# A change to a kernel

A Trainium2 kernel in raw Bass. Each change is traced through the code before it is run; then its result is given, and at the end why.

## The inputs

From the reference program:

~~~python
D_MODEL = 1024
BATCH = 1
SEQ = 1024
DEPTH = 1
HEAD_DIM = 64
A_HEADS = 8
A_KV = 2
A_REP = A_HEADS // A_KV
A_WINDOW = 128
A_BLOCK = 128
B_HEADS = 8
B_KV = 2
B_REP = B_HEADS // B_KV
CMP_LEN = 32
CMP_STRIDE = 16
CMP_HIDDEN = 256
SEL_BLOCK = 64
SEL_TOPN = 16
SEL_Q_CHUNK = 64
B_WINDOW = 512
B_WIN_BLOCK = 128
N_BUCKETS = 32
MAX_EXACT = 16
MAX_DIST = 128
TOTAL_HEADS = A_HEADS + B_HEADS
N_GROUPS = 4
EXPERTS_PER_GROUP = 8
N_EXPERTS = N_GROUPS * EXPERTS_PER_GROUP
TOP_K_IN_GROUP = 2
EXPERT_FF = 512
MOE_BLOCK = 128
RMS_EPS = 1e-5
NEG = -1e30
FORCE = 1e9
A_QW = A_HEADS * HEAD_DIM
A_KVW = A_KV * HEAD_DIM
B_QW = B_HEADS * HEAD_DIM
B_KVW = B_KV * HEAD_DIM
IN_SIZES = (A_QW, A_KVW, A_KVW, B_QW, B_KVW, B_KVW, B_KVW, B_KVW, B_KVW, B_KVW, 3 * B_HEADS, 2 * D_MODEL)
IN_COLS = sum(IN_SIZES)
kernel_name = "hybrid_swa_sink_nsa_hier_moe"
_drawn_inputs = setup_inputs
def setup_inputs(seed: int = 0) -> dict:
    key = jax.random.key(seed)
    keys = iter(jax.random.split(key, 24))
    nrm = lambda shape, scale: jax.random.normal(next(keys), shape, jnp.float32) * scale
    L = DEPTH
    return {
        "x": nrm((BATCH, SEQ, D_MODEL), 1.0),
        "rel_bias": nrm((N_BUCKETS, TOTAL_HEADS), 0.5),
        "norm_mix": 1.0 + nrm((L, D_MODEL), 0.1),
        "w_in": nrm((L, D_MODEL, IN_COLS), D_MODEL ** -0.5),
        "a_sinks": nrm((L, A_HEADS), 0.5),
        "cmp_pos_k": nrm((L, CMP_LEN, HEAD_DIM), 0.5),
        "cmp_w1_k": nrm((L, CMP_LEN * HEAD_DIM, CMP_HIDDEN), (CMP_LEN * HEAD_DIM) ** -0.5),
        "cmp_w2_k": nrm((L, CMP_HIDDEN, HEAD_DIM), CMP_HIDDEN ** -0.5),
        "cmp_pos_v": nrm((L, CMP_LEN, HEAD_DIM), 0.5),
        "cmp_w1_v": nrm((L, CMP_LEN * HEAD_DIM, CMP_HIDDEN), (CMP_LEN * HEAD_DIM) ** -0.5),
        "cmp_w2_v": nrm((L, CMP_HIDDEN, HEAD_DIM), CMP_HIDDEN ** -0.5),
        "w_br_a": nrm((L, A_QW, D_MODEL), A_QW ** -0.5),
        "w_br_b": nrm((L, B_QW, D_MODEL), B_QW ** -0.5),
        "w_out": nrm((L, D_MODEL, D_MODEL), D_MODEL ** -0.5),
        "norm_ffn": 1.0 + nrm((L, D_MODEL), 0.1),
        "w_group": nrm((L, D_MODEL, N_GROUPS), D_MODEL ** -0.5),
        "b_group": nrm((L, N_GROUPS), 0.01),
        "w_expert": nrm((L, D_MODEL, N_EXPERTS), D_MODEL ** -0.5),
        "b_expert": nrm((L, N_EXPERTS), 0.01),
        "w1": nrm((L, N_EXPERTS, D_MODEL, EXPERT_FF), D_MODEL ** -0.5),
        "w3": nrm((L, N_EXPERTS, D_MODEL, EXPERT_FF), D_MODEL ** -0.5),
        "w2": nrm((L, N_EXPERTS, EXPERT_FF, D_MODEL), EXPERT_FF ** -0.5),
        "norm_final": 1.0 + nrm((D_MODEL,), 0.1),
    }
def setup_inputs(seed=0):
    import zlib
    import numpy as np
    out = dict(_drawn_inputs(seed))
    spreads = {}
    factors = {'a_sinks': 6.97, 'b_group': 3.968, 'b_expert': 4.384}
    for name, (base, spread) in spreads.items():
        noise = np.random.default_rng([zlib.crc32(name.encode()), seed]).standard_normal(out[name].shape)
        drawn = base * np.exp(spread * noise) if base else spread * noise
        out[name] = __import__('jax').numpy.asarray(drawn.astype(out[name].dtype))
    for name, factor in factors.items():
        out[name] = (out[name] * factor).astype(out[name].dtype)
    return out
~~~

## The kernel

This version passes the check below. Parts that the changes do not touch are left out, as marked.

~~~python
from contextlib import ExitStack
import numpy as np
import concourse.bass as bass
from concourse import mybir
F32 = mybir.dt.float32
BF16 = mybir.dt.bfloat16
I32 = mybir.dt.int32
ALU = mybir.AluOpType
ACT = mybir.ActivationFunctionType
X = mybir.AxisListType.X
P = 128
SEQ = 1024
D = 1024
DH = 64
# ... lines 15 to 17 left out
NE = 32
NG = 4
EPG = NE // NG
# ... lines 21 to 28 stand in the diff
SC = DH ** -0.5
GELU_C = 0.7978845608028654
# ... lines 31 to 56 left out
def build(nc, t, out):
    ctx = ExitStack()
    def sb(name, shape, dt=F32):
        return ctx.enter_context(nc.sbuf_tensor(name, shape, dt))
    def sem(name):
        return ctx.enter_context(nc.semaphore(name))
    def scratch(name, shape, dt=F32):
        return nc.dram_tensor(name, shape, dt, kind="Internal").ap()
# ... lines 65 to 71 stand in the diff
    BA = sb("BA", [P, 25600])
    def wa(a, b, pat=None, /, **kw):
        v = WA[:, a:b]
        return v.rearrange(pat, **kw) if pat else v
    def ba(a, b, pat=None, /, **kw):
        v = BA[:, a:b]
        return v.rearrange(pat, **kw) if pat else v
    hnT = wa(0, 8192, "p (k t) -> p k t", k=KT)
# ... lines 80 to 83 left out
    no_row = wa(20480, 20992).bitcast(I32)
# ... lines 85 to 88 left out
    xt = [wa(10496 + 1024 * i, 11520 + 1024 * i) for i in range(5)] + [wa(22528, 23552), wa(23552, 24576), ba(13312, 14336)]
# ... lines 90 to 97 left out
    xs = ba(17408, 19456, "p (b n) -> p b n", b=2)
    ws = ba(19456, 25600, "p (s k n) -> p s k n", s=6, k=KT)
    pT = ba(7168, 22528, "p (s g r t) -> p s g r t", s=15, g=2, r=REP)
    PB = ba(22528, 25600, "p (b n) -> p b n", b=3)
    SLOT0 = {"S": 0, "W": 8, "A": 13}
    wout = ba(0, 8192, "p (k n) -> p k n", k=KT)
    mT = ba(8192, 16384, "p (t k n) -> p t k n", t=TT, k=KT)
# ... lines 105 to 109 left out
    ident = sb("ident", [P, P])
    tri = sb("tri", [P, P], BF16)
    ones = sb("ones", [P, P], BF16)
    winmask = sb("winmask", [P, P], BF16)
    cmpmask = sb("cmpmask", [P, TT, 64], BF16)
    gT = sb("gT", [P, KT])
# ... lines 116 to 125 left out
    eps_t = sb("eps_t", [P, 1])
    stat = sb("stat", [P, 3, TT])
    rowok = sb("rowok", [P, 1])
    mx = sb("mx", [P, 4, 8])
    ngm = sb("ngm", [P, 4, 2])
    den = sb("den", [P, 4, 8])
    esk = sb("esk", [P, 4, 2])
    rin = sb("rin", [P, 4, 8])
# ... lines 134 to 140 stand in the diff
        kz_zero bias_ps bias_vec bias_out bias_in dve_step pool_step xblk_done hid_ps gelu_act gelu_dve cmp_ps cmp_done
# ... lines 142 to 149 stand in the diff
    w_in_k = w_in.rearrange("(k p) n -> p k n", p=P)
    blocks = [("kc", BKC, BKC + 64), ("vc", BVC, BVC + 64)]
# ... lines 152 to 185 left out
    NS = len(slots)
    def slot(s):
# ... lines 188 to 193 stand in the diff
    for n, u in enumerate(units):
        spent += unit_cost(u)
# ... lines 196 to 201 left out
                tile_done_at.setdefault(n, []).append(step_no // KT - 1)
        steps_at.append(here)
# ... lines 204 to 218 stand in the diff
    fjunk = wa(16384, 17408)
    slot_at = [(wa, 0), (wa, 12288), (ba, 12288)]
    W1 = [at(o, o + 4096, "p (k n) -> p k n", k=KT) for at, o in slot_at]
    W3 = [at(o + 4096, o + 8192, "p (k n) -> p k n", k=KT) for at, o in slot_at]
    W2 = [at(o + 8192, o + 12288, "p (k n) -> p k n", k=4) for at, o in slot_at]
    NW = len(slot_at)
# ... lines 225 to 241 left out
    entry = small[:, 368:496].bitcast(I32).rearrange("p (t n) -> p t n", t=TT)
    slotx_i = small[:, 496:512].bitcast(I32).rearrange("p (t c) -> p t c", c=2)
    cnt_i = ba(5312, 5344).bitcast(I32)
    nblk_i = ba(5344, 5376).bitcast(I32)
    starts_f = ba(5376, 5376 + NE + 1)
    base32 = ba(5440, 5472)
    moved = ba(5472, 5488)
    reach, far, block_row, number = ba(5504, 5536), ba(5536, 5537), ba(5537, 5538), ba(5538, 5539)
    block_row_i = BA[0:1, 5540:5540 + P].bitcast(I32)
# ... lines 251 to 261 stand in the diff
    rbias = ba(24320, 24356)
    junk2 = ba(24576, 25600)
    wdiag = ba(24576, 25600, "p (j c n) -> p j c n", j=TT // 2, c=2)
# ... lines 265 to 271 stand in the diff
            src = t[name].rearrange(order, p=P)[bass.ds(e, 1)].rearrange("e p k n -> (e p) k n")
            sp.dma_start(dst[par][:, :, :], src).then_inc(S[f"we{3 * par + j}"], 16)
    def summed(i):
        return fin_h[:, i, :] if i % 2 else PS[:, i:i + 2, :].rearrange("p a n -> p (a n)")
    def store_out(sp, i):
        sp.wait_ge(S["comb_done"], i + 1)
# ... lines 278 to 287 left out
    def evacuate(eng, name, c, h, bank, copy):
        ps = PS[:, bank, :]
        tk = 512 * h
        if name in ("kc", "vc"):
            w = "kv".index(name[0])
            cut = 1 if h == 0 else 0
            for g in range(2):
                src = ps[DH * g:DH * g + DH, :]
# ... lines 296 to 322 left out
    def _(sp):
# ... lines 324 to 361 left out
        sp.wait_ge(S["xs_ready"], TT)
        for wi in range(2):
            gate_weights(wi)
        sp.wait_ge(S["kz_zero"], 1)
# ... lines 366 to 369 left out
        for n in range(NGT):
            dt, j, hf = n // 4, n // 2 % 2, n % 2
            sp.wait_ge(S["gate_act"], n + 1)
            sp.dma_start(gates_d[dt, :, j, 512 * hf:512 * hf + 512], gst[:, n % 2, :]).then_inc(S[f"gst{n % 2}"], 16)
# ... lines 374 to 380 stand in the diff
        for b in range(2):
            sp.wait_ge(S[f"gst{b}"], 16 * NGT // 2)
        for dt in range(KT):
# ... lines 384 to 387 left out
            for j in range(2):
                for g in range(2):
                    sp.dma_start(wbr[DH * g:DH * g + DH, b, 4 * j:4 * j + 4, :],
                                 wbr_d[j][g, :, :, P * dt:P * dt + P]).then_inc(S[f"m_in{b}"], 16)
            sp.dma_start(gin[:, b, :, :], gates_d[dt]).then_inc(S[f"m_in{b}"], 16)
            if dt == 2:
                sp.wait_ge(S["t_done"], len(groups))
# ... lines 395 to 404 stand in the diff
            if i >= 2:
                sp.wait_ge(S["h2_done"], i - 1)
# ... lines 407 to 411 left out
            if i >= 1:
                sp.wait_ge(S["h2_done"], i)
                sp.dma_start(h2_d[P * (i - 1):P * i, :], h2[:, (i - 1) % 2, :]).then_inc(S[f"h2_st{(i - 1) % 2}"], 16)
                store_normed(i - 1)
        sp.wait_ge(S["h2_done"], TT)
        sp.dma_start(h2_d[SEQ - P:SEQ, :], h2[:, (TT - 1) % 2, :]).then_inc(S[f"h2_st{(TT - 1) % 2}"], 16)
# ... lines 418 to 422 left out
        load_expert(sp, 2, 2, rows_first=True)
        sp.wait_ge(S["routed"], 1)
        def reload(e, par):
            used = sp.value_load(starts_i[0:1, bass.ds(e - NW + 1, 1)], min_val=1, max_val=MAXB)
# ... lines 427 to 441 left out
    def _(pe):
# ... lines 443 to 445 left out
        pe.wait_ge(S["const_ready"], 1)
        def turn_tokens(i):
            pe.wait_ge(S["xs_ready"], i + 1)
            if i >= 2:
                pe.wait_ge(S["hnT_done"], i - 1)
            for k in range(KT):
# ... lines 452 to 457 stand in the diff
            pe.wait_ge(S["xblk_done"], w + 1)
# ... lines 459 to 464 left out
        for j, (name, c, h) in enumerate(jobs):
            evacuated(j)
            if j in (0, 2):
                pe.wait_ge(S["hnT_done"], 4 if j == 0 else TT)
# ... lines 469 to 506 left out
        def scores(u):
# ... lines 508 to 523 left out
            if br == "A":
                for g in range(2):
                    rows = slice(DH * g, DH * g + DH)
# ... lines 527 to 532 left out
            else:
                w = 1 if br == "S" else 2
                for a in range(0, n, 512):
                    e = min(n, a + 512)
                    for g in range(2):
                        rows, bank = slice(DH * g, DH * g + DH), 2 * ((u + g) % 2) + a // 512
# ... lines 539 to 542 left out
        def turn(u):
            i, br, h, kbs = units[u]
            pe.wait_ge(S["scaled"], u + 1)
            for n in range(first_group[u], first_group[u + 1]):
                if n >= 2:
                    pe.wait_ge(S["evac_act" if n % 2 == 0 else "evac_dve"], n // 2)
                for m, (g, kb) in enumerate(groups[n][1]):
                    if br == "A":
                        src = PB[:, u % 3, P * (len(kbs) * g + kb):P * (len(kbs) * g + kb) + P]
                    elif br == "C":
                        src = pc[:, 2 * kb:2 * kb + 2, :]
                    else:
                        src = PB[:, u % 3, P * kb:P * kb + P]
                    mm = pe.transpose(PS[:, 4 + n % 2, P * m:P * m + P], src, ident[:, :])
                mm.then_inc(S["t_done"], 1)
        def values(i, br):
# ... lines 559 to 569 left out
            else:
                bank, w = 7, "ASW".index(br)
# ... lines 572 to 653 left out
        for i in range(TT):
            if i >= 2:
                pe.wait_ge(S["h2_done"], i - 1)
# ... lines 657 to 663 left out
                router(i - 1)
# ... lines 665 to 685 stand in the diff
        pe.wait_ge(S["x_blk"], 16)
        turn_rows()
# ... lines 688 to 727 stand in the diff
            i = 2 * j
            pe.wait_ge(S[f"fin_in{i}"], 16)
            for n in range(2):
                cols = slice(512 * n, 512 * n + 512)
                pe.matmul(PS[:, 2 * j + n, :], ident[:, :], fin_h[:, i, cols], start=True, stop=False)
# ... lines 733 to 737 left out
            mm.then_inc(S["fin_ps"], 1)
    @block.scalar
# ... lines 740 to 746 stand in the diff
            act.wait_ge(S["act_step"], i + 1)
            nc.scalar.activation(stat[:, 1, i:i + 1], stat[:, 0, i:i + 1], ACT.Sqrt, bias=eps_t[:, :],
                                 scale=1.0 / D).then_inc(S["std_done"], 1)
        for j, (name, c, h) in enumerate(jobs):
# ... lines 751 to 755 left out
            if j in (15, 23):
                w = 0 if j == 15 else 1
                act.wait_ge(S["gelu_arg"], w + 1)
# ... lines 759 to 769 left out
        def exponential(n):
# ... lines 771 to 784 left out
            else:
                src = PS[:, s0:s0 + 2, :].rearrange("p a n -> p (a n)")[:, 0:nk]
# ... lines 787 to 819 left out
        for i in range(TT + 1):
# ... lines 821 to 827 left out
            if i < TT:
                act.wait_ge(S["h2_done"], i + 1)
                nc.scalar.activation(junk2[:, :], h2[:, i % 2, :], ACT.Square,
                                     accum_out=stat[:, 0, i:i + 1]).then_inc(S["act_step"], 1)
                act.wait_ge(S["act_step"], TT + i + 1)
# ... lines 833 to 864 stand in the diff
                act.wait_ge(S["comb_sum"], i // 2 + 1)
            else:
                act.wait_ge(S["fin_ps"], i // 2 + 1)
            nc.scalar.activation(fjunk[:, :], summed(i), ACT.Square,
                                 accum_out=stat[:, 0, i:i + 1]).then_inc(S["act_step"], 1)
            act.wait_ge(S["act_step"], 2 * TT + i + 1)
            nc.scalar.activation(stat[:, 1, i:i + 1], stat[:, 0, i:i + 1], ACT.Sqrt, bias=eps_t[:, :],
                                 scale=1.0 / D).then_inc(S["comb_std"], 1)
    @block.vector
    def _(dve):
        steps = [0]
        def step(ins):
            steps[0] += 1
# ... lines 878 to 897 stand in the diff
            dve.tensor_tensor(xblk[:, :, :, :], src, pos[:, w, :].unsqueeze(2).unsqueeze(3).to_broadcast([P, 16, 2, NB]),
                              ALU.add).then_inc(S["xblk_done"], 1)
# ... lines 900 to 910 left out
                dve.tensor_scalar(nsink[:, :, :], sinks[:, :, :], -1.0, None, ALU.mult).then_inc(S["nsink_done"], 1)
# ... lines 912 to 925 left out
                dve.tensor_tensor(gel[:, 0, :], gel[:, 0, :], gel[:, 2, :], ALU.mult).then_inc(S["gelu_arg"], 1)
# ... lines 927 to 1032 left out
        def choose(m):
# ... lines 1034 to 1042 left out
            dve.tensor_tensor(assign[:, NE * m:NE * m + NE], onehot[:, m, 0, :], onehot[:, m, 1, :], ALU.add) \
                .then_inc(S["assigned"], 1)
            step(dve.tensor_tensor(hit[:, m:m + 1], onehot[:, m, 0, 0:1], onehot[:, m, 1, 0:1], ALU.add))
        def place(m):
            dve.wait_ge(S["route_ps"], m + 1)
            step(dve.tensor_tensor(row32, next_row, PS[:, 7, 0:NE], ALU.add))
            dve.tensor_scalar(sel[:, m, :], sel_no, row32[:, 0:1], hit[:, m:m + 1], ALU.is_equal, ALU.mult) \
                .then_inc(S["sel_done"], 1)
            step(dve.tensor_tensor(next_row, next_row, PS[:, 7, NE:2 * NE], ALU.add))
# ... lines 1052 to 1058 stand in the diff
        dve.wait_ge(S["wr_ready"], 1)
        dve.wait_ge(S["tables"], 1)
        for i in range(TT + 1):
# ... lines 1062 to 1066 left out
            if i < TT:
# ... lines 1068 to 1073 left out
                src = PS[:, 2 * (i % 2):2 * (i % 2) + 2, :].rearrange("p a n -> p (a n)")
                dve.scalar_tensor_tensor(h2[:, i % 2, :], src, 0.5, xr[:, i % 2, :], ALU.mult, ALU.add) \
                    .then_inc(S["h2_done"], 1)
                dve.wait_ge(S["h2_std"], i + 1)
                dve.wait_ge(S["h2_done"], i + 1)
                step(dve.reciprocal(stat[:, 2, i:i + 1], stat[:, 1, i:i + 1]))
                dve.scalar_tensor_tensor(mT[:, i, :, :], h2[:, i % 2, :].rearrange("p (n k) -> p k n", k=KT),
                                         stat[:, 2, i:i + 1], gff.rearrange("p (n k) -> p k n", k=KT),
                                         ALU.mult, ALU.mult).then_inc(S["hn2_done"], 1)
# ... lines 1083 to 1090 stand in the diff
            dst = starts_f[:, 1:NE + 1] if k == 4 else sums[1 - k % 2][:, 16:48]
            step(dve.tensor_tensor(dst, src[:, 16:48], src[:, 16 - far_by:48 - far_by], ALU.add))
        step(dve.tensor_copy(starts_i[:, :], starts_f[:, :]))
        dve.sem_inc(S["routed"], 1)
        step(dve.tensor_tensor(G4[3][:, :, :], lgs[:, :, 0:NG], top[:, 0, :].unsqueeze(2).to_broadcast([P, TT, NG]), ALU.subtract))
        dve.tensor_tensor(G8[4], top[:, 2, :], top[:, 1, :], ALU.subtract).then_inc(S["route_arg"], 1)
# ... lines 1097 to 1099 left out
        dve.scalar_tensor_tensor(block_row, number, float(SLOTS), far, ALU.mult, ALU.add).then_inc(S["row_col"], 1)
        dve.wait_ge(S["row_ps"], 1)
        dve.tensor_copy(block_row_i, PS[0:1, 6, 0:P]).then_inc(S["row_tab"], 1)
# ... lines 1103 to 1106 left out
        dve.tensor_tensor(slots_i[:, :, :].rearrange("p c t -> p t c"), moved.rearrange("p (t c) -> p t c", c=2), slot_f,
                          ALU.add).then_inc(S["slots_done"], 1)
        dve.wait_ge(S["route_exp"], 1)
        step(dve.tensor_reduce(G8[6], G4[4][:, :, :], X, ALU.add))
        step(dve.scalar_tensor_tensor(G8[7], G8[5], 1.0, G8[6], ALU.add, ALU.mult))
        step(dve.reciprocal(tokw[:, 0, :], G8[7]))
        step(dve.tensor_tensor(tokw[:, 1, :], tokw[:, 0, :], G8[5], ALU.mult))
        for j in range(TT // 2):
# ... lines 1115 to 1134 stand in the diff
                return
            dve.wait_ge(S[f"fin_in{i}"], 16)
# ... lines 1137 to 1139 left out
            dve.scalar_tensor_tensor(fin_h[:, i, :], fin_y[:, i, 1, :], tokw[:, 1, i:i + 1], fin_h[:, i, :],
                                     ALU.mult, ALU.add).then_inc(S["comb_sum"], 1)
        for n in range(TT + 1):
# ... lines 1143 to 1147 left out
            dve.wait_ge(S["comb_std"], i + 1)
            step(dve.reciprocal(stat[:, 2, i:i + 1], stat[:, 1, i:i + 1]))
            dve.scalar_tensor_tensor(fin_h[:, i, :], summed(i), stat[:, 2, i:i + 1], gfin[:, :],
                                     ALU.mult, ALU.mult).then_inc(S["comb_done"], 1)
    @block.gpsimd
    def _(pool):
        steps = [0]
        def step(ins):
            steps[0] += 1
# ... lines 1157 to 1164 stand in the diff
        step(g.memset(rowok[:, :], 1.0))
        step(g.memset(cmpmask[:, :, :], 0.0))
        step(g.affine_select(out=ident[:, :], in_=ident[:, :], compare_op=ALU.not_equal, fill=1.0, base=0,
                             pattern=[[-1, P]], channel_multiplier=1))
        pool.sem_inc(S["const_ready"], 1)
        for dst, src in SMALL:
# ... lines 1171 to 1177 stand in the diff
        step(g.affine_select(out=winmask[:, :], in_=winmask[:, :], compare_op=ALU.is_gt, fill=8 * NEG, base=0,
                        pattern=[[1, P]], channel_multiplier=-1))
        step(g.affine_select(out=rowok[:, :], in_=rowok[:, :], compare_op=ALU.is_ge, fill=0.0, base=-31,
                        pattern=[[0, 1]], channel_multiplier=1))
        g.affine_select(out=cmpmask[:, :, :], in_=cmpmask[:, :, :], compare_op=ALU.is_ge, fill=8 * NEG, base=-31,
                        pattern=[[P, TT], [-16, 64]], channel_multiplier=1).then_inc(S["masks_ready"], 1)
# ... lines 1184 to 1200 left out
        pool.dma_start(gff_k, t["norm_ffn"].rearrange("(k p) -> p k", p=P),
                       allow_slow_non_contiguous=True).then_inc(S["wr_in"], 16)
        pool.dma_start(wr[:, :, 0:NG], t["w_group"].rearrange("(k p) n -> p k n", p=P)).then_inc(S["wr_in"], 16)
        pool.dma_start(wr[:, :, NG:NG + NE], t["w_expert"].rearrange("(k p) n -> p k n", p=P)).then_inc(S["wr_in"], 16)
        pool.dma_start(rbias[:, 0:NG], t["b_group"].partition_broadcast(P)).then_inc(S["wr_in"], 16)
        pool.dma_start(rbias[:, NG:NG + NE], t["b_expert"].partition_broadcast(P)).then_inc(S["wr_in"], 16)
        step(g.iota(rev4, [[-1, NG]], base=NG, channel_multiplier=0, allow_small_or_imprecise_dtypes=True))
# ... lines 1208 to 1221 stand in the diff
            .then_inc(S["wr_ready"], 1)
        def scatter_ids(i):
            pool.wait_ge(S["slotx_done"], i + 1)
            for c in range(2):
                g.indirect_dma_start(ids_d[:, :], bass.IndirectOffsetOnAxis(ap=slotx_i[:, i, c:c + 1], axis=0),
                                     entry[:, i, :], None).then_inc(S["scattered"], 16)
        pool.wait_ge(S["zero_done"], 16 * (ZPARTS + 1))
        for i in range(TT - 2):
            scatter_ids(i)
# ... lines 1231 to 1259 stand in the diff
            for c in range(2):
                g.indirect_dma_start(fin_y[:, i, c, :], None, rows_d[0:MAXB * SLOTS, :],
                                     bass.IndirectOffsetOnAxis(ap=slots_i[:, c, i:i + 1], axis=0)).then_inc(S[f"g_in{i}"], 16)
# ... lines 1263 to 1273 left out
    arrays.update(bucket_hot=hot, distance_mask=mask)
# ... lines 1275 to 1282 left out
~~~

## The check

Each version is built for the chip and then run in the instruction-level simulator with its race detector on. The run must end, and the outputs must be finite and agree with the reference within bounds. A version can fail by a data race, a semaphore race, a deadlock, NaN or inf, wrong values, a read of memory that it has not written, or a refusal by the build. The simulator fills memory that was never written with NaN and refuses most reads of bytes that still belong to an earlier tile. The race detector takes semaphore waits and drains, with what follows from them, as order. Queue order serves between TensorE's matmuls and transposes, except in the row-tile case below; on another engine it does not order a compute instruction's write after an earlier compute instruction's read, whatever the distance. It also counts as data races, when nothing orders them, two engines on one PSUM bank and 32-partition quadrant, reads included; two matmuls from different row tiles of one tiling mode into one bank and quadrant; and two Pool instructions in which different Q7 cores both read or both write the same 16 partitions, the cores being counted from each operand's start partition. A wait on an engine's compute instruction covers its earlier compute instructions. Most reads of SBUF or PSUM bytes last written under another tensor's name are refused, padding included.

## Change 1, to the kernel above

~~~diff
--- before.py
+++ after.py
@@ -21,8 +21,9 @@
 FF = 512
 TT = SEQ // P
 KT = D // P
-SLOTS = 64
-MAXB = NE + 2 * SEQ // SLOTS
+SLOTS = 32
+MAXB = 2 * NE + 2 * SEQ // SLOTS - 2
+FIRST = 2 * SLOTS
 ENTRY = 16
 EPS = 1e-5
 NEG = -1e30
@@ -65,7 +66,7 @@
     rvec_d = scratch("rvec_d", (16, P, RV))
     h2_d = scratch("h2_d", (SEQ, D))
     rows_d = scratch("rows_d", (MAXB * SLOTS, D))
-    hn_d = scratch("hn_d", (2 * SEQ, D // 2))
+    hn_d = scratch("hn_d", (SEQ, D))
     ids_d = scratch("ids_d", ((NE + 1) * SEQ, ENTRY), I32)
     gates_d = scratch("gates_d", (KT, P, 2, SEQ))
     WA = sb("WA", [P, 24576])
@@ -134,7 +135,7 @@
     slots_i = sb("slots_i", [P, 2, TT], I32)
     tokw = sb("tokw", [P, 2, TT])
     starts_i = sb("starts_i", [P, NE + 1], I32)
-    ids = sb("ids", [P, 2], I32)
+    ids = sb("ids", [P, 4], I32)
     PS = ctx.enter_context(nc.psum_tensor("PS", [P, 8, 512], F32))
     names = """small_in gT_in x_in0 x_in1 x_in2 x_in3 x_in4 x_in5 x_in6 x_in7 const_ready std_done xs_ready xT_ps hnT_done
         w_in0 w_in1 w_in2 w_in3 w_in4 w_in5 vg_in w1_in0 w1_in1 proj_ps proj_act proj_dve
@@ -142,8 +143,8 @@
         s_ready front exp_done back scaled t_done evac_act evac_dve pv_done o_evac
         m_in0 m_in1 merge_ps gate_act merge_dve wout_in gff_in xr_in0 xr_in1 out_ps h2_done h2_std
         hn2_done h2T_ps h2T_done log_ps log_done zero_done routed scattered hn_st ids_in rows_due row_col row_ps row_tab ids_held slotx_done slots_done wr_in
-        we0 we1 we2 we3 we4 we5 we6 we7 we8 x_blk x_tr xT_evac mm1 mm3 tanh_done hid_done hT_ps hT_done y_ps y_evac y_st
-        g_in0 g_in1 fin_in0 fin_in1 fin_in2 fin_in3 fin_in4 fin_in5 fin_in6 fin_in7 g_in2 g_in3 g_in4 g_in5 g_in6 g_in7 comb_std comb_done out_st0 out_st1 act_step h2_st0 h2_st1 gate_in gw_in0 gw_in1 gst0 gst1 hu_done loop_left gelu_arg tanh_gates nsink_done comb_sum gfin_in assigned wdiag_done fin_ps wr_ready sel_done first_ps first_ids route_arg route_exp route_ps masks_ready tables y_free""".split()
+        we0 we1 we2 we3 we4 we5 we6 we7 we8 x_blk x_tr xT_evac mm13 tanh_done hid_done hT_ps hT_done y_ps y_evac y_st
+        g_in0 g_in1 fin_in0 fin_in1 fin_in2 fin_in3 fin_in4 fin_in5 fin_in6 fin_in7 g_in2 g_in3 g_in4 g_in5 g_in6 g_in7 comb_std comb_done out_st0 out_st1 act_step h2_st0 h2_st1 gate_in gw_in0 gw_in1 gst0 gst1 hu_done loop_left gelu_arg tanh_gates nsink_done comb_sum gfin_in assigned wdiag_done fin_ps eps_ready wr_ready sel_done first_ps first_ids route_arg route_exp route_ps masks_ready tables y_free""".split()
     S = {n: sem(n) for n in names}
     block = ctx.enter_context(nc.Block())
     w_in = t["w_in"]
@@ -188,6 +189,7 @@
         return slots[s] if 0 <= s < NS else []
     NGT = 4 * KT
     ZPARTS = 8
+    ZROWS = MAXB * SLOTS * D // (512 * P)
     steps_at, tile_done_at = [], {}
     whole = sum(unit_cost(u) for u in units[:-4])
     spent, step_no = 0.0, 0
@@ -204,15 +206,15 @@
     assert step_no == NGT * KT
     def groups_before(n, parity):
         return (n + 1 - parity) // 2
-    xin = ba(8192, 8704)
-    xT = ba(9216, 9728, "p (k n) -> p k n", k=KT)
-    xT_out = xT.rearrange("p (h c) n -> p c h n", h=2)
-    xT_ps = PS[:, 7, :].rearrange("p (c h n) -> p c h n", c=4, h=2)
-    th = ba(9728, 9984)
-    hu = ba(9984, 10240)
-    hv = ba(10240, 10496)
-    hT = ba(10496, 10752, "p (j n) -> p j n", j=2)
-    ysb = ba(10752, 11264)
+    xin = BA[0:SLOTS, 8192:9216]
+    xT = ba(9216, 9472, "p (k n) -> p k n", k=KT)
+    xT_ps = PS[:, 7, 0:KT * SLOTS].rearrange("p (k n) -> p k n", k=KT)
+    th = BA[0:FIRST, 9728:9984]
+    hu = BA[FIRST:2 * FIRST, 9984:10240]
+    hv = BA[0:FIRST, 10240:10496]
+    hT = ba(10496, 10624, "p (j n) -> p j n", j=2)
+    hT_ps = PS[:, 2, 0:2 * FIRST].rearrange("p (j n) -> p j n", j=2)
+    ysb = BA[0:SLOTS, 10752:11776]
     fin_h = ba(12288, 20480, "p (t n) -> p t n", t=TT)
     fin_y = wa(0, 16384, "p (t k n) -> p t k n", t=TT, k=2)
     gfin = ba(20480, 21504)
@@ -251,11 +253,11 @@
     spread = ba(640, 1152, "p (j n) -> p j n", n=NE)
     assign = sb("assign", [P, 2 * P], BF16)
     gates_flat = gates[:, :, :].rearrange("p t n -> p (t n)")
-    sel_no = gates_flat[:, 0:SLOTS]
+    sel_no = gates_flat[:, 0:FIRST]
     hit = gates_flat[:, 64:72]
     gff_k = gates_flat[:, 72:80]
-    tok_f = gates_flat[:, 80:112].rearrange("p (h m c) -> p h m c", h=2, c=2)
-    tok = winmask[:, 0:32].rearrange("p (h m c) -> p h m c", h=2, c=2)
+    tok_f = gates_flat[:, 80:96].rearrange("p (m c) -> p m c", c=2)
+    tok = winmask[:, 0:16].rearrange("p (m c) -> p m c", c=2)
     sel = cmpmask[:, :, :]
     sums = [gates_flat[:, 96:144], gates_flat[:, 144:192]]
     wr = ba(23552, 24320, "p (k n) -> p k n", k=KT)
@@ -265,7 +267,7 @@
     def load_expert(sp, e, par, used=None, rows_first=False):
         for j, (name, dst, k) in enumerate((("w1", W1, KT), ("w3", W3, KT), ("w2", W2, 4))):
             if used is not None:
-                sp.wait_ge(S[("mm1", "mm3", "y_ps")[j]], used)
+                sp.wait_ge(S[("mm13", "mm13", "y_ps")[j]], used)
             if rows_first and j == 1:
                 sp.wait_ge(S["x_blk"], 16)
             order = "e (k p) n -> e p k n" if name == "w2" else "e (p k) n -> e p k n"
@@ -374,7 +376,7 @@
             if hf == 1 and n // 2 + 2 < 2 * KT:
                 gate_weights(n // 2 + 2)
             if n < ZPARTS:
-                a, e = MAXB * n // ZPARTS, MAXB * (n + 1) // ZPARTS
+                a, e = ZROWS * n // ZPARTS, ZROWS * (n + 1) // ZPARTS
                 sp.dma_start(rows_z[:, a:e, :], no_row.bitcast(F32).unsqueeze(1).to_broadcast([P, e - a, 512])) \
                     .then_inc(S["zero_done"], 16)
         wbr_d = [t[n].rearrange("(g r d) n -> g d r n", g=2, r=REP) for n in ("w_br_a", "w_br_b")]
@@ -395,10 +397,9 @@
                 sp.wait_ge(S["pv_done"], len(pv_order))
                 sp.dma_start(wout[:, :, :], t["w_out"].rearrange("(k p) n -> p k n", p=P)).then_inc(S["wout_in"], 16)
                 sp.dma_start(gff, t["norm_ffn"].partition_broadcast(P)).then_inc(S["gff_in"], 16)
-        hn_rows = hn_d.rearrange("(t h) n -> t (h n)", h=2)
         def store_normed(i):
             sp.wait_ge(S["hn2_done"], i + 1)
-            sp.dma_start(hn_rows[P * i:P * i + P, :], mT[:, i, :, :].rearrange("p k n -> p (k n)")) \
+            sp.dma_start(hn_d[P * i:P * i + P, :], mT[:, i, :, :].rearrange("p k n -> p (k n)")) \
                 .then_inc(S["hn_st"], 16)
         sp.wait_ge(S["merge_ps"], 2 * KT)
         for i in range(TT):
@@ -452,6 +453,8 @@
                 mm = pe.transpose(PS[:, 4 + 2 * (i % 2) + k // 4, P * (k % 4):P * (k % 4) + P],
                                   xs[:, i % 2, P * k:P * k + P], ident[:, :])
             mm.then_inc(S["xT_ps"], 1)
+        for _ in range(14):
+            pe.transpose(PS[:, 0, 0:P], ident[:, :], ident[:, :])
         for i in range(4):
             turn_tokens(i)
         def hidden(w):
@@ -665,21 +668,27 @@
             project(i, 1, range(KT // 2, KT)).then_inc(S["out_ps"], 1)
         def first_rows(m):
             pe.wait_ge(S["sel_done"], m + 1)
-            for h in range(2):
-                mm = pe.matmul(PS[DH * h:DH * h + DH, 0, 0:2], sel[:, m, :], tok[:, h, m, :],
-                               start=(m == 0), stop=(m == TT - 1), skip_group_check=True)
-            return mm
+            return pe.matmul(PS[0:FIRST, 0, 0:2], sel[:, m, :], tok[:, m, :],
+                             start=(m == 0), stop=(m == TT - 1), skip_group_check=True)
+        def keep_busy(count):
+            for _ in range(count):
+                pe.transpose(PS[:, 1, 0:P], ident[:, :], ident[:, :])
+        pe.wait_ge(S["h2_done"], TT - 1)
+        keep_busy(8)
         turn_summed(TT - 1)
         rank(TT - 2)
+        keep_busy(5)
         router(TT - 1)
-        pe.wait_ge(S["h2_done"], TT - 1)
         for m in range(TT - 1):
             first_rows(m)
+        keep_busy(24)
         rank(TT - 1)
         first_rows(TT - 1).then_inc(S["first_ps"], 1)
+        pe.wait_ge(S["h2_done"], TT)
+        keep_busy(10)
         def turn_rows():
-            for c in range(4):
-                mm = pe.transpose(PS[:, 7, P * c:P * c + P], xin[:, P * c:P * c + P], ident[:, :])
+            for k in range(KT):
+                mm = pe.transpose(xT_ps[:, k, :], xin[:, P * k:P * k + P], ident[0:SLOTS, 0:SLOTS])
             mm.then_inc(S["x_tr"], 1)
         pe.sem_inc(S["x_tr"], 1)
         pe.wait_ge(S["slotx_done"], TT)
@@ -688,40 +697,54 @@
         pe.wait_ge(S["row_col"], 1)
         pe.transpose(PS[0:1, 6, 0:P], block_row, ident[:, :]).then_inc(S["row_ps"], 1)
         pe.wait_ge(S["routed"], 1)
-        def expert(e, nth, par):
-            lo = pe.value_load(starts_i[0:1, bass.ds(e, 1)], min_val=0, max_val=MAXB)
-            hi = pe.value_load(starts_i[0:1, bass.ds(e + 1, 1)], min_val=1, max_val=MAXB)
-            landed = pe.snap(nth * 16)
-            with pe.Fori(lo, hi) as b:
-                rows_in = pe.snap(b * 16 + 32)
-                pe.wait_ge(S["xT_evac"], b + 1)
-                for bank, w in ((0, W1), (1, W3)):
-                    pe.wait_ge(S[f"we{3 * par + bank}"], landed)
-                    for k in range(KT):
-                        for h in range(2):
-                            mm = pe.matmul(PS[DH * h:DH * h + DH, bank, 0:256], xT[:, k, :],
-                                           w[par][:, k, 256 * h:256 * h + 256], start=(k == 0), stop=(k == KT - 1))
-                    mm.then_inc(S["mm1" if bank == 0 else "mm3"], 1)
-                halves = [pe.snap(b * 2 + 1), pe.snap(b * 2 + 2)]
-                pe.wait_ge(S["x_blk"], rows_in)
-                turn_rows()
-                for j in range(2):
-                    pe.wait_ge(S["hid_done"], halves[j])
-                    pe.transpose(PS[:, 2 + 2 * j, 0:P], hv[:, P * j:P * j + P], ident[:, :]).then_inc(S["hT_ps"], 1)
-                pe.wait_ge(S[f"we{3 * par + 2}"], landed)
-                for j in range(2):
-                    pe.wait_ge(S["hT_done"], halves[j])
-                    for h in range(2):
-                        for n in range(2):
-                            mm = pe.matmul(PS[DH * n:DH * n + DH, 3, :], hT[:, j, SLOTS * h:SLOTS * h + SLOTS],
-                                           W2[par][:, 2 * h + j, 512 * n:512 * n + 512],
-                                           start=(j == 0 and h == 0), stop=(j == 1 and h == 1))
-                mm.then_inc(S["y_ps"], 1)
-        with pe.Fori(0, NE // NW) as e3:
+        def hidden_sums(b, par, landed):
+            pe.wait_ge(S["xT_evac"], pe.snap(b + 1))
+            for n in range(2):
+                pe.wait_ge(S[f"we{3 * par + n}"], landed)
+            for k in range(KT):
+                for q in range(4):
+                    w = (W1, W3)[q // 2][par]
+                    mm = pe.matmul(PS[SLOTS * q:SLOTS * q + SLOTS, 0, 0:256], xT[:, k, :],
+                                   w[:, k, 256 * (q % 2):256 * (q % 2) + 256], start=(k == 0), stop=(k == KT - 1))
+            mm.then_inc(S["mm13"], 1)
+            pe.wait_ge(S["x_blk"], pe.snap(b * 16 + 32))
+            turn_rows()
+        def put_out(n_done, par, landed):
+            pe.wait_ge(S["hT_done"], n_done)
+            pe.wait_ge(S["y_evac"], n_done)
+            pe.wait_ge(S[f"we{3 * par + 2}"], landed)
+            for j in range(2):
+                for h in range(2):
+                    for n in range(4):
+                        mm = pe.matmul(PS[SLOTS * n:SLOTS * n + SLOTS, 3, 0:256], hT[:, j, SLOTS * h:SLOTS * h + SLOTS],
+                                       W2[par][:, 2 * h + j, 256 * n:256 * n + 256],
+                                       start=(j == 0 and h == 0), stop=(j == 1 and h == 1))
+            mm.then_inc(S["y_ps"], 1)
+        def turn_hidden(b):
+            pe.wait_ge(S["hid_done"], pe.snap(b + 1))
+            for j in range(2):
+                mm = pe.transpose(hT_ps[:, j, :], hv[:, P * j:P * j + P], ident[0:FIRST, 0:FIRST])
+            mm.then_inc(S["hT_ps"], 1)
+        def expert(e, par, landed, landed_before):
+            lo = pe.value_load(starts_i[0:1, bass.ds(e, 1)], min_val=0, max_val=MAXB - 2)
+            hi = pe.value_load(starts_i[0:1, bass.ds(e + 1, 1)], min_val=2, max_val=MAXB)
+            hidden_sums(lo, par, landed)
+            if landed_before is not None:
+                put_out(lo, (par - 1) % NW, landed_before)
+            turn_hidden(lo)
+            with pe.Fori(lo + 1, hi) as b:
+                hidden_sums(b, par, landed)
+                put_out(b, par, landed)
+                turn_hidden(b)
+        for e in range(NW):
+            expert(e, e, 16, None if e == 0 else 16)
+        with pe.Fori(1, NE // NW) as e3:
             for par in range(NW):
-                expert(e3 * NW + par, e3 + 1, par)
+                expert(e3 * NW + par, par, pe.snap(e3 * 16 + 16), pe.snap(e3 * 16 if par == 0 else e3 * 16 + 16))
         for e in range(NE - NE % NW, NE):
-            expert(e, e // NW + 1, e % NW)
+            expert(e, e % NW, 16 * (e // NW + 1), 16 * ((e - 1) // NW + 1))
+        total = pe.value_load(starts_i[0:1, NE:NE + 1], min_val=2 * NE, max_val=MAXB)
+        put_out(total, (NE - 1) % NW, 16 * ((NE - 1) // NW + 1))
         pe.wait_ge(S["loop_left"], 1)
         pe.wait_ge(S["wdiag_done"], TT)
         for j in range(TT // 2):
@@ -740,7 +763,8 @@
     def _(act):
         act.dma_start(gT[:, :], t["norm_mix"].rearrange("(k p) -> p k", p=P), allow_slow_non_contiguous=True) \
             .then_inc(S["gT_in"], 16)
-        act.wait_ge(S["const_ready"], 1)
+        act.wait_ge(S["eps_ready"], 1)
+        nc.scalar.activation(esk[:, 0, 0:1], eps_t[:, :], ACT.Sqrt)
         for i in range(TT):
             act.wait_ge(S[f"x_in{i}"], 16)
             nc.scalar.activation(xsq, xt[i], ACT.Square, accum_out=stat[:, 0, i:i + 1]).then_inc(S["act_step"], 1)
@@ -833,32 +857,35 @@
                 nc.scalar.activation(stat[:, 1, i:i + 1], stat[:, 0, i:i + 1], ACT.Sqrt, bias=eps_t[:, :],
                                      scale=1.0 / D).then_inc(S["h2_std"], 1)
         act.wait_ge(S["x_tr"], 2)
-        nc.scalar.copy(xT_out, xT_ps).then_inc(S["xT_evac"], 1)
+        nc.scalar.copy(xT, xT_ps).then_inc(S["xT_evac"], 1)
         act.wait_ge(S["route_arg"], 1)
         nc.scalar.activation(G4[4][:, :, :], G4[3][:, :, :], ACT.Exp)
         nc.scalar.activation(G8[5][:, :], G8[4][:, :], ACT.Exp).then_inc(S["route_exp"], 1)
         act.wait_ge(S["routed"], 1)
-        total = act.value_load(starts_i[0:1, NE:NE + 1], min_val=NE, max_val=MAXB)
+        total = act.value_load(starts_i[0:1, NE:NE + 1], min_val=2 * NE, max_val=MAXB)
+        act.sem_inc(S["y_evac"], 1)
         def gate_and_rows(b):
-            act.wait_ge(S["mm1"], b + 1)
-            nc.scalar.activation(th[:, :], PS[:, 0, 0:256], ACT.Tanh, scale=0.5).then_inc(S["tanh_done"], 1)
+            act.wait_ge(S["mm13"], b + 1)
+            nc.scalar.activation(th, PS[0:FIRST, 0, 0:256], ACT.Tanh, scale=0.5).then_inc(S["tanh_done"], 1)
             act.wait_ge(S["x_tr"], b + 3)
-            act.wait_ge(S["mm3"], b + 1)
-            nc.scalar.copy(xT_out, xT_ps).then_inc(S["xT_evac"], 1)
+            nc.scalar.copy(xT, xT_ps).then_inc(S["xT_evac"], 1)
         def put_rows(b):
             act.wait_ge(S["y_ps"], b + 1)
-            nc.scalar.copy(ysb[:, :], PS[:, 3, :]).then_inc(S["y_evac"], 1)
-            act.wait_ge(S["y_evac"], b + 1)
-            for n in range(2):
-                act.dma_start(rows_d[bass.ds(b * SLOTS, SLOTS), 512 * n:512 * n + 512],
-                              ysb[DH * n:DH * n + DH, :]).then_inc(S["y_st"], 16)
+            for n in range(4):
+                y = nc.scalar.copy(ysb[:, 256 * n:256 * n + 256], PS[SLOTS * n:SLOTS * n + SLOTS, 3, 0:256])
+            y.then_inc(S["y_evac"], 1)
+            act.wait_ge(S["y_evac"], b + 2)
+            act.dma_start(rows_d[bass.ds(b * SLOTS, SLOTS), :], ysb).then_inc(S["y_st"], 16)
         gate_and_rows(0)
+        gate_and_rows(1)
         put_rows(0)
-        with act.Fori(1, total) as b:
+        with act.Fori(2, total) as b:
             gate_and_rows(b)
-            act.wait_ge(S["y_st"], act.snap(b * 32))
-            put_rows(b)
-        act.wait_ge(S["y_st"], act.snap(total * 32))
+            act.wait_ge(S["y_st"], act.snap(b * 16 - 16))
+            put_rows(act.snap(b - 1))
+        act.wait_ge(S["y_st"], act.snap(total * 16 - 16))
+        put_rows(act.snap(total - 1))
+        act.wait_ge(S["y_st"], act.snap(total * 16))
         act.sem_inc(S["loop_left"], 1)
         for i in range(TT):
             if i % 2:
@@ -878,20 +905,27 @@
             ins.then_inc(S["dve_step"], 1)
             dve.wait_ge(S["dve_step"], steps[0])
         dve.wait_ge(S["gT_in"], 16)
-        for i in range(TT + 1):
-            if i < TT:
-                dve.wait_ge(S["std_done"], i + 1)
-                step(dve.reciprocal(stat[:, 2, i:i + 1], stat[:, 1, i:i + 1]))
-                if i >= 2:
-                    dve.wait_ge(S["xT_ps"], i - 1)
-                dve.tensor_scalar(xs[:, i % 2, :], xt[i], stat[:, 2, i:i + 1], None, ALU.mult) \
-                    .then_inc(S["xs_ready"], 1)
+        def scale_tokens(i):
+            dve.wait_ge(S["std_done"], i + 1)
+            step(dve.reciprocal(stat[:, 2, i:i + 1], stat[:, 1, i:i + 1]))
+            if i >= 2:
+                dve.wait_ge(S["xT_ps"], i - 1)
+            dve.tensor_scalar(xs[:, i % 2, :], xt[i], stat[:, 2, i:i + 1], None, ALU.mult).then_inc(S["xs_ready"], 1)
+        def take_tokens(m):
+            dve.wait_ge(S["xT_ps"], m + 1)
+            src = PS[:, 4 + 2 * (m % 2):6 + 2 * (m % 2), :].rearrange("p a (k n) -> p (a k) n", n=P)
+            dve.tensor_tensor(hnT[:, :, P * m:P * m + P], src, gT[:, :].unsqueeze(2).to_broadcast([P, KT, P]),
+                              ALU.mult).then_inc(S["hnT_done"], 1)
+        for i in range(4):
+            scale_tokens(i)
             if i >= 1:
-                m = i - 1
-                dve.wait_ge(S["xT_ps"], m + 1)
-                src = PS[:, 4 + 2 * (m % 2):6 + 2 * (m % 2), :].rearrange("p a (k n) -> p (a k) n", n=P)
-                dve.tensor_tensor(hnT[:, :, P * m:P * m + P], src, gT[:, :].unsqueeze(2).to_broadcast([P, KT, P]),
-                                  ALU.mult).then_inc(S["hnT_done"], 1)
+                take_tokens(i - 1)
+        take_tokens(3)
+        for i in range(4, TT):
+            scale_tokens(i)
+            if i >= 5:
+                take_tokens(i - 1)
+        take_tokens(TT - 1)
         def blocks_plus_pos(w):
             b = c2[:, w, 0, 0:1]
             src = bass.AP(b.tensor, b.offset, [list(b.ap[0]), [2, 16], [SEQ, 2], [16, NB]])
@@ -1052,7 +1086,10 @@
             step(dve.tensor_tensor(pick, onehot[:, m, :, :], row32.unsqueeze(1).to_broadcast([P, 2, NE]), ALU.mult))
             if m == TT - 1:
                 dve.wait_ge(S["first_ps"], 1)
-                dve.tensor_scalar(ids[:, 1:2], PS[:, 0, 0:1], PS[:, 0, 1:2], None, ALU.add).then_inc(S["first_ids"], 1)
+                for n in range(2):
+                    rows = slice(SLOTS * n, SLOTS * n + SLOTS)
+                    dve.tensor_scalar(ids[0:SLOTS, 2 + n:3 + n], PS[rows, 0, 0:1], PS[rows, 0, 1:2], None, ALU.add) \
+                        .then_inc(S["first_ids"], 1)
             step(dve.tensor_reduce(slot_f[:, m, :], pick, X, ALU.add))
             dve.tensor_copy(slotx_i[:, m, :], slot_f[:, m, :]).then_inc(S["slotx_done"], 1)
         dve.wait_ge(S["gff_in"], 16)
@@ -1083,8 +1120,8 @@
         place(TT - 1)
         dve.wait_ge(S["tables"], 2)
         step(dve.scalar_tensor_tensor(cnt_i, next_row, float(SLOTS - 1), first_row, ALU.add, ALU.subtract))
-        step(dve.tensor_scalar(nblk_i, cnt_i, 6, None, ALU.arith_shift_right))
-        step(dve.tensor_scalar(sums[0][:, 16:48], nblk_i, 1, None, ALU.max))
+        step(dve.tensor_scalar(nblk_i, cnt_i, 5, None, ALU.arith_shift_right))
+        step(dve.tensor_scalar(sums[0][:, 16:48], nblk_i, 2, None, ALU.max))
         step(dve.memset(starts_f[:, 0:1], 0.0))
         for k in range(5):
             src, far_by = sums[k % 2], 2 ** k
@@ -1115,20 +1152,16 @@
             for c in range(2):
                 dve.tensor_scalar(wdiag[:, j, c, :], ident[:, :], tokw[:, c, 2 * j:2 * j + 1], None, ALU.mult) \
                     .then_inc(S["wdiag_done"], 1)
-        total = dve.value_load(starts_i[0:1, NE:NE + 1], min_val=NE, max_val=MAXB)
+        total = dve.value_load(starts_i[0:1, NE:NE + 1], min_val=2 * NE, max_val=MAXB)
         with dve.Fori(0, total) as b:
+            dve.wait_ge(S["mm13"], b + 1)
             dve.wait_ge(S["tanh_done"], b + 1)
-            dve.scalar_tensor_tensor(hu[:, :], th[:, :], 1.0, PS[:, 0, 0:256], ALU.add, ALU.mult).then_inc(S["hu_done"], 1)
+            dve.scalar_tensor_tensor(hu, th, 1.0, PS[0:FIRST, 0, 0:256], ALU.add, ALU.mult).then_inc(S["hu_done"], 1)
             dve.wait_ge(S["hu_done"], b + 1)
-            dve.wait_ge(S["mm3"], b + 1)
-            halves = [dve.snap(b * 2 + 1), dve.snap(b * 2 + 2)]
-            for j in range(2):
-                part = slice(P * j, P * j + P)
-                dve.scalar_tensor_tensor(hv[:, part], hu[:, part], 0.5, PS[:, 1, part], ALU.mult, ALU.mult) \
-                    .then_inc(S["hid_done"], 1)
-            for j in range(2):
-                dve.wait_ge(S["hT_ps"], halves[j])
-                dve.tensor_copy(hT[:, j, :], PS[:, 2 + 2 * j, 0:P]).then_inc(S["hT_done"], 1)
+            dve.scalar_tensor_tensor(hv, hu, 0.5, PS[FIRST:2 * FIRST, 0, 0:256], ALU.mult, ALU.mult) \
+                .then_inc(S["hid_done"], 1)
+            dve.wait_ge(S["hT_ps"], b + 1)
+            dve.tensor_copy(hT, hT_ps).then_inc(S["hT_done"], 1)
         dve.wait_ge(S["gfin_in"], 16)
         def add_rows(i):
             if i % 2 == 0:
@@ -1157,8 +1190,8 @@
             ins.then_inc(S["pool_step"], 1)
             pool.wait_ge(S["pool_step"], steps[0])
         g = nc.gpsimd
+        g.memset(eps_t[:, :], EPS).then_inc(S["eps_ready"], 1)
         step(g.memset(ident[:, :], 0.0))
-        step(g.memset(eps_t[:, :], EPS))
         step(g.memset(ones[:, :], 1.0))
         step(g.memset(tri[:, :], 1.0))
         step(g.memset(winmask[:, :], 0.0))
@@ -1171,7 +1204,7 @@
             pool.dma_start(dst, src, allow_slow_non_contiguous=True).then_inc(S["small_in"], 16)
         step(g.memset(kcz[:, :], 0.0))
         step(g.memset(vcz[:, :], 0.0))
-        g.memset(no_row, 2 * SEQ).then_inc(S["kz_zero"], 1)
+        g.memset(no_row, SEQ).then_inc(S["kz_zero"], 1)
         pool.wait_ge(S["kz_zero"], 1)
         step(g.affine_select(out=tri[:, :], in_=tri[:, :], compare_op=ALU.is_gt, fill=0.0, base=0,
                         pattern=[[1, P]], channel_multiplier=-1))
@@ -1208,14 +1241,13 @@
         step(g.iota(rev32, [[-1, NE]], base=NE, channel_multiplier=0, allow_small_or_imprecise_dtypes=True))
         step(g.iota(first_row, [[SEQ, NE]], base=0, channel_multiplier=0, allow_small_or_imprecise_dtypes=True))
         step(g.iota(next_row, [[SEQ, NE]], base=0, channel_multiplier=0, allow_small_or_imprecise_dtypes=True))
-        step(g.iota(sel_no, [[1, SLOTS]], base=0, channel_multiplier=0, allow_small_or_imprecise_dtypes=True))
-        step(g.iota(tok_f[:, :, :, 0], [[1, 2], [0, TT]], base=0, channel_multiplier=2, allow_small_or_imprecise_dtypes=True))
-        step(g.iota(tok_f[:, :, :, 1], [[0, 2], [2 * P, TT]], base=0, channel_multiplier=0,
-                    allow_small_or_imprecise_dtypes=True))
+        step(g.iota(sel_no, [[1, FIRST]], base=0, channel_multiplier=0, allow_small_or_imprecise_dtypes=True))
+        step(g.iota(tok_f[:, :, 0], [[0, TT]], base=0, channel_multiplier=1, allow_small_or_imprecise_dtypes=True))
+        step(g.iota(tok_f[:, :, 1], [[P, TT]], base=0, channel_multiplier=0, allow_small_or_imprecise_dtypes=True))
         step(g.tensor_copy(tok, tok_f))
         for buf in sums:
             step(g.memset(buf[:, 0:16], 0.0))
-        g.iota(entry, [[2 * P, TT], [1, ENTRY]], base=0, channel_multiplier=2).then_inc(S["tables"], 1)
+        g.iota(entry, [[P, TT], [0, ENTRY]], base=0, channel_multiplier=1).then_inc(S["tables"], 1)
         pool.wait_ge(S["tables"], 1)
         pool.wait_ge(S["wr_in"], 80)
         g.tensor_tensor(wr[:, :, 0:NG + NE], wr[:, :, 0:NG + NE], gff_k.unsqueeze(2).to_broadcast([P, KT, NG + NE]), ALU.mult) \
@@ -1231,29 +1263,33 @@
         pool.wait_ge(S["out_ps"], TT)
         g.iota(number, [[0, 1]], base=0, channel_multiplier=1, allow_small_or_imprecise_dtypes=True).then_inc(S["tables"], 1)
         scatter_ids(TT - 2)
-        pool.wait_ge(S["first_ids"], 1)
+        pool.wait_ge(S["first_ids"], 2)
         pool.wait_ge(S["hn_st"], 16 * TT)
-        g.indirect_dma_start(xin[:, :], None, hn_d[:, :], bass.IndirectOffsetOnAxis(ap=ids[:, 1:2], axis=0)) \
+        g.indirect_dma_start(xin, None, hn_d[:, :], bass.IndirectOffsetOnAxis(ap=ids[0:SLOTS, 2:3], axis=0)) \
             .then_inc(S["x_blk"], 16)
         scatter_ids(TT - 1)
+        pool.wait_ge(S["x_tr"], 2)
+        g.indirect_dma_start(xin, None, hn_d[:, :], bass.IndirectOffsetOnAxis(ap=ids[0:SLOTS, 3:4], axis=0)) \
+            .then_inc(S["x_blk"], 16)
         pool.wait_ge(S["scattered"], 16 * 2 * TT)
         def load_ids(row):
-            for n in range(2):
-                pool.dma_start(ids[SLOTS * n:SLOTS * n + SLOTS, 0:1], ids_d[bass.ds(row, SLOTS), n:n + 1],
-                               allow_slow_non_contiguous=True).then_inc(S["ids_in"], 16)
+            pool.dma_start(ids[0:SLOTS, 0:1], ids_d[bass.ds(row, SLOTS), 0:1],
+                           allow_slow_non_contiguous=True).then_inc(S["ids_in"], 16)
         pool.wait_ge(S["row_tab"], 1)
-        load_ids(pool.value_load(block_row_i[0:1, 1:2], min_val=0, max_val=NE * SEQ))
-        total = pool.value_load(starts_i[0:1, NE:NE + 1], min_val=NE, max_val=MAXB)
-        with pool.Fori(1, total + 1) as b:
-            pool.wait_ge(S["ids_in"], pool.snap(b * 32))
+        load_ids(pool.value_load(block_row_i[0:1, 2:3], min_val=0, max_val=NE * SEQ))
+        total = pool.value_load(starts_i[0:1, NE:NE + 1], min_val=2 * NE, max_val=MAXB)
+        pool.wait_ge(S["ids_in"], 16)
+        g.tensor_copy(ids[0:SLOTS, 1:2], ids[0:SLOTS, 0:1]).then_inc(S["ids_held"], 1)
+        with pool.Fori(2, total + 1) as b:
+            pool.wait_ge(S["ids_held"], pool.snap(b - 1))
+            load_ids(pool.value_load(block_row_i[0:1, bass.ds(b + 1, 1)], min_val=0, max_val=NE * SEQ))
             pool.wait_ge(S["x_tr"], pool.snap(b + 1))
             pool.sem_inc(S["rows_due"], 1)
-            g.tensor_copy(ids[:, 1:2], ids[:, 0:1]).then_inc(S["ids_held"], 1)
-            pool.wait_ge(S["ids_held"], b)
+            g.indirect_dma_start(xin, None, hn_d[:, :], bass.IndirectOffsetOnAxis(ap=ids[0:SLOTS, 1:2], axis=0),
+                                 bounds_check=SEQ - 1, oob_is_err=False).then_inc(S["x_blk"], 16)
+            pool.wait_ge(S["ids_in"], pool.snap(b * 16))
             pool.sem_inc(S["rows_due"], 1)
-            g.indirect_dma_start(xin[:, :], None, hn_d[:, :], bass.IndirectOffsetOnAxis(ap=ids[:, 1:2], axis=0),
-                                 bounds_check=2 * SEQ - 1, oob_is_err=False).then_inc(S["x_blk"], 16)
-            load_ids(pool.value_load(block_row_i[0:1, bass.ds(b + 1, 1)], min_val=0, max_val=NE * SEQ))
+            g.tensor_copy(ids[0:SLOTS, 1:2], ids[0:SLOTS, 0:1]).then_inc(S["ids_held"], 1)
         pool.wait_ge(S["slots_done"], 1)
         pool.wait_ge(S["loop_left"], 1)
         for i in range(TT):
~~~

### Trace

1. Hunks in order.
- `SLOTS` 64→32, `MAXB` = 64+64−2 = 126, `FIRST` = 64.
- `hn_d` becomes (1024, 1024); `ids` becomes [128, 4].
- `mm1`/`mm3` merge into `mm13`; `eps_ready` is new; `ZROWS` = 126·32·1024/65536 = 63.
- New views: `xin` [32,1024], `xT` [128,8,32], `xT_ps` bank 7, `th`/`hv` partitions 0–63, `hu` partitions 64–127, `hT`, `hT_ps` bank 2, `ysb` [32,1024].
- `tok_f`, `tok` reshaped; `sel_no` now sliced by `FIRST`.
- `load_expert` waits on `mm13`; the zero fill uses `ZROWS`; `store_normed` writes `hn_d`.
- PE: 14 filler transposes into bank 0, `keep_busy` into bank 1, new `first_rows` and `turn_rows`; the expert loop is split into `hidden_sums`, `put_out`, `turn_hidden`.
- ACT: `eps_ready` wait, Sqrt into `esk`, seeded `y_evac`, `put_rows` one block late.
- DVE: token order, two first-id columns, shift 5, max 2, new block loop.
- Pool: `eps_t` first, `no_row`, iotas, two first gathers, reordered gather loop.

2. Sizes. The sum of max(2, ⌈c/32⌉) with expert 0 holding 64 rows or fewer: each expert costs at most 2 + (c−33)/32 rounded up, so the total stays under 126. Pool reads `block_row_i` up to index total+1 ≤ 127, inside P = 128. The old constant agrees with the `ZROWS` formula: 64·64·1024/65536 = 64 = old `MAXB`. `ysb` ends at 11776, below W slot 2 at 12288; `xin` ends at 9216 where `xT` starts.

3. Start-up. ACT drops the `const_ready` wait; it reads `eps_t`, covered by `eps_ready`. The write to `esk[:, 0, 0:1]` has no increment, but later waits on `act_step` cover it. The fillers in bank 0 follow the `const_ready` wait and precede the projection matmuls on the same queue; the Trainium skill, PSUM — Partial Sum Buffer, states that matmuls start and finish in program order. DVE reordering: `take_tokens(3)` needs `xT_ps` ≥ 4, supplied by `turn_tokens(3)` after `xs_ready` 4 and `hnT_done` 2. No cycle arises.

4. Does `keep_busy` in bank 1 collide with DVE? DVE reads banks 0–1 for even i and 2–3 for odd i. The last even tile is 6, whose read increments `h2_done` to 7 = TT−1, and `pe.wait_ge(S["h2_done"], TT - 1)` now precedes `keep_busy(8)`. Tile 7 uses banks 2–3. The first-id read touches bank 0 only. `turn_summed`, `rank` and `router` are left out.

5. First ids. `PS[rows, 0, 0:1]` with pointer scalar `PS[rows, 0, 1:2]`: one tensor input from PSUM, rows 0–31 and 32–63, written by `first_rows` into `PS[0:64]`. Unused slots sum to 0, a valid row. Pool waits `first_ids` ≥ 2. The second gather overwrites `xin` after `x_tr` ≥ 2, the first `turn_rows`. `hidden_sums(0)` overwrites bank 0 after `routed`, which DVE raises behind `step` waits.

6. PE and ACT counts. `hidden_sums(0)` waits `xT_evac` 1, `x_blk` 32, and raises `x_tr` to 3; `gate_and_rows(0)` waits `x_tr` 3. Block b: `x_blk` 16b+32, `x_tr` b+3. Pool trip b=2 waits `x_tr` 3 and gathers block 2, giving 48, the value `hidden_sums(1)` needs. Last trip b=total gives 16(total+1) = 16(total−1)+32.
- `xT` overwritten after `mm13` b+1; bank 7 overwritten after `xT_evac` b+1.
- Bank 0 in `hidden_sums(b)`: ACT's tanh is covered by `xT_evac`; DVE's reads by `hid_done` b in `turn_hidden(b−1)`.
- Bank 0 ACT against DVE: DVE waits `tanh_done`.
- Bank 2 in `turn_hidden(b)`: `put_out(b)` waited `hT_done` b. `hT` rewritten after `hT_ps` b+1, which follows `put_out(b)` on PE.
- Bank 3: `put_out(n)` waits `y_evac` n; seed 1 plus copies of blocks 0..n−2 gives n. `put_rows(0)` waits 2.
- `ysb`: trip 2 waits `y_st` 16, the final call 16(total−1). One DMA in flight.
All four column tiles start at 0, 32, 64, 96 in separate quadrants, each with its own `start`.

7. Row tiles. `turn_rows` uses rows 0–31 and `turn_hidden` rows 0–63, all at row position 0, in banks 7 and 2. No two row tiles share a bank among these transposes.

8. DVE operands. `hu` (partitions 64–127) takes `th` from SBUF 0–63 and PSUM 0–63; `hv` takes `hu` and PSUM 64–127. Each has one SBUF input, so the two-quadrant hang condition is not met. W1 halves sit in quadrants 0, 1 and W3 halves in 2, 3, so `hu` row r pairs with W3 row 64+r. After the transpose `hT[:, j, 32h:32h+32]` holds ff 256h+128j+p, matching `W2[:, 2h+j]`. `th` rewrite: `mm13` b+2 follows `hid_done` b+1. `hu` rewrite follows the `hT_ps` wait.

9. Weight reload. With `used` = end block of the old expert, `y_ps` reaches `used` at `put_out(lo)` of the next expert, which needs only `we` of slots already loaded. `landed_before` for e3=1, par=0 is 16 for slot 2; e=30 gives 16·10 for slot 2, e=31 gives 176 for slot 0. The loop around `reload` is left out.

10. Pool loop, `ids[:,0:1]`. Trip b waits `ids_held` b−1 before `load_ids` rewrites it. The copy reads it after `ids_in` 16b: preload 16, trip 2 gives 32. Closed by those two waits. Trip 2's gather reads `ids[:,1:2]` after `ids_held` 1.

11. Pool loop, `ids[0:32, 1:2]`: is the copy ordered after the gather that reads it? Trip b runs: gather (`x_blk`), `wait_ge(ids_in, 16b)`, `sem_inc(rows_due)`, `g.tensor_copy(ids[0:SLOTS, 1:2], ids[0:SLOTS, 0:1])`.
- The gather's only completion signal is `x_blk`, and Pool does not wait on it.
- `ids_in` counts `load_ids`, issued before the gather, so it says nothing of the gather. The Trainium skill, DMA: Bandwidth & Descriptors, states that the completion semaphore is the ordering an author has and that a shared queue is no substitute.
- The `x_tr` wait b+1 = 3 stands before the gather; it implies `x_blk` 32, the two first gathers, not 48.
- In the old loop the copy followed `x_tr` ≥ b+1, raised by a `turn_rows` that had waited for the previous gather on `x_blk`. The move to the end of the trip loses that chain.
- `sem_inc(rows_due)` is an increment, not a wait or drain; whether anything waits on it is in lines left out, and it cannot hold Pool back.
The check takes waits and drains, with what follows from them, as order, and Pool's queue puts no compute instruction's write after an earlier DMA's read. So in trip 2 the copy's write is unordered against the gather's read of its offsets.

12. Remaining places. `entry` column 0 holds the token id p+128t; `no_row` = 1024 is skipped by `bounds_check=SEQ - 1`, leaving earlier `xin` rows. `tok` values up to 896 are exact in bf16. `tok_f` ends at 96 where `sums[0]` begins.

13. Weighing. Counts, banks and operands close. The write-after-read on `ids[0:32, 1:2]` occurs on the first loop trip on every schedule, since total ≥ 64. A build refusal of the partition-shifted copies or the 32-row transposes would come earlier, but no printed line shows one. The residual chance of a pass lies in the detector placing the offset read at issue. The forecast is a data race.

Verdict before the run: it fails with a data race (chance of passing: 17 in 100).

### Result

The version failed with a data race.

~~~text
RaceCondition: Single-core race (core 0)
WRITE(ids) without proper synchronization with prior op READ(ids) that updates x_blk to 48, but this WRITE only waited on x_blk >= 32.
Prior Instruction I-9599 :  PL DMACopy out=[dt.float32@BA_set+8192:[[25600, 32], [1, 1024]]] in=[dt.float32@hn_d_set:[[1024, 1024], [1, 1024]], dt.int32@ids_set+1:[[4, 32], [1, 1]], R[Pool_val_1023_9597]] queue=qPoolDynamic mode=Copy oob_is_err=False cce_op=AluOpType.bypass single_packet=False ant_dge_precooked=False  update:S[x_blk]+=16
Current Instruction I-9604 :  PL TensorCopy out=[dt.int32@ids_set+1:[[4, 32], [1, 1]]] in=[dt.int32@ids_set:[[4, 32], [1, 1]]]  update:S[ids_held]++1
~~~

## Why change 1 failed

Another version passed the same check. Against the failing version (the hunks that bear on the fault; 4 others are left out):

~~~diff
--- before.py
+++ after.py
@@ -1288,6 +1291,7 @@
             g.indirect_dma_start(xin, None, hn_d[:, :], bass.IndirectOffsetOnAxis(ap=ids[0:SLOTS, 1:2], axis=0),
                                  bounds_check=SEQ - 1, oob_is_err=False).then_inc(S["x_blk"], 16)
             pool.wait_ge(S["ids_in"], pool.snap(b * 16))
+            pool.wait_ge(S["x_blk"], pool.snap(b * 16 + 16))
             pool.sem_inc(S["rows_due"], 1)
             g.tensor_copy(ids[0:SLOTS, 1:2], ids[0:SLOTS, 0:1]).then_inc(S["ids_held"], 1)
         pool.wait_ge(S["slots_done"], 1)
~~~

The change moved `g.tensor_copy(ids[0:SLOTS, 1:2], ids[0:SLOTS, 0:1])` to the end of the Pool loop trip, behind the gather that takes its offsets from `ids[0:SLOTS, 1:2]`. In trip b = 2 the gather (I-9599) raises `x_blk` from 32 to 48. The copy (I-9604) follows after `wait_ge(S["ids_in"], pool.snap(b * 16))`, which counts `load_ids` and not the gather. The latest knowledge Pool has of `x_blk` comes through `x_tr` ≥ 3: that `turn_rows` waited for `b * 16 + 32` = 32 in `hidden_sums(0)`. Hence "only waited on x_blk >= 32".

The rule is the check's own: semaphore waits and drains, with what follows from them, are order, and queue order does not put a compute instruction's write after an earlier DMA's read. In the original kernel the copy stood behind the `x_tr` ≥ b+1 wait, whose `turn_rows` had waited on `x_blk` for the previous gather.

The repair adds `pool.wait_ge(S["x_blk"], pool.snap(b * 16 + 16))` before the copy: 48 at b = 2, the gather's own completion. That is a cure, since the order is real.

Whether a chip is harmed is not run. The Trainium skill, DMA: Bandwidth & Descriptors, gives the completion semaphore as the ordering an author has, but does not say when the Pool cores fetch a gather's offsets.

The trace in hindsight. The forecast was right. Step 11 decided it, with the same pair and the same values, 32 against 48.

Step 2 is false once. "each expert costs at most 2 + (c−33)/32 rounded up": at c = 0 this gives 1, while `max` gives 2. "the total stays under 126" is true, but does not follow from that bound. `first_row` spaces the experts `SEQ` = 1024 rows apart, and with at most 1024 of the 2048 rows to an expert the largest sum is 124: for example one expert with 993 rows (32 blocks), one with 1024 (32) and thirty at the minimum of 2 blocks. The step's condition "with expert 0 holding 64 rows or fewer" stands in no printed line: the `max` of 2 treats all 32 experts alike. Steps 4 and 9 rested on left-out lines.

The result settles step 13's doubts: the build accepted the kernel, and the detector holds the offset read until `x_blk` rises. The trace named no second fault.

To carry over. To carry over: when a write to the offset column of an indirect DMA is moved within a loop, check that a wait on that DMA's completion semaphore, direct or through a chain, or an explicit Pool drain stands between the DMA and the write, and for a chain compute the value it actually reaches on the first trip.
